# A change to a kernel

A Trainium2 kernel in raw Bass. Each change is traced through the code before it is run; then its result is given, and at the end why.

## The inputs

From the reference program:

~~~python
D_MODEL = 1024
BATCH = 1
SEQ = 256
DEPTH = 2
CTX_LEN = 256
GRID_W = 64
N_MOD = 9
D_FF = 2816
NORM_EPS = 1e-6
RWKV_HEAD = 64
D_RWKV = 3 * D_MODEL // 4
RWKV_HEADS = D_RWKV // RWKV_HEAD
DECAY_RANK = 64
ICLR_RANK = 64
GATE_RANK = 128
DECAY_SCALE = 0.606531
GN_EPS = 64e-5
D_FOURIER = D_MODEL // 4
FOURIER_GROUPS = 4
FOURIER_GROUP = D_FOURIER // FOURIER_GROUPS
D_A_IN = 3 * D_RWKV + DECAY_RANK + ICLR_RANK + GATE_RANK
D_EVEN_IN = D_A_IN + D_FOURIER
D_MIX_EVEN = D_RWKV + D_FOURIER
D_CONV = 3 * D_MODEL // 4
CONV_WIDTH = 31
POOL_WIDTHS = (2, 4, 8, 16)
D_POOL = D_MODEL // 4
POOL_GROUP = D_POOL // len(POOL_WIDTHS)
D_ODD_IN = 2 * D_CONV + D_POOL
D_MIX_ODD = D_CONV + D_POOL
DN_ALPHA = (2.0 * DEPTH) ** 0.25
DN_BETA = (8.0 * DEPTH) ** -0.25
LN_EPS = 1e-5
RG_WIDTH = D_MODEL
RG_BLOCKS = 16
RG_BLOCK = RG_WIDTH // RG_BLOCKS
CONV_W = 4
RG_C = 8.0
GLA_HEADS = 4
GLA_DK = (D_MODEL // 2) // GLA_HEADS
GLA_DV = D_MODEL // GLA_HEADS
GLA_RANK = 16
MLA_V = 128
def setup_inputs(seed=0):
    out = dict(first_inputs(seed))
    for name, value in second_inputs(seed + 1).items():
        if name != "x":
            out[name + "_2"] = value
    return out
def setup_inputs(seed=0):
    import zlib
    import numpy as np
    out = dict(_drawn_inputs(seed))
    spreads = {}
    factors = {'ctx': 3.627,
     'c_ctx': 5.616,
     'e_k_k': 6.907,
     'e_gn_w': 6.038,
     'e_gn_b': 8.0,
     'o_conv_b': 8.0,
     'o_cnorm_g': 4.989,
     'o_pool_scale': 3.985,
     'mod_b_2': 4.684,
     'conv_b_2': 8.0,
     'rg_ba_2': 31.733,
     'rg_bx_2': 8.0,
     'gla_wa2_2': 3.402,
     'gla_ba_2': 8.0,
     'gla_norm_g_2': 8.0,
     'q_norm_g_2': 8.0,
     'kv_norm_g_2': 8.0}
    for name, (base, spread) in spreads.items():
        noise = np.random.default_rng([zlib.crc32(name.encode()), seed]).standard_normal(out[name].shape)
        drawn = base * np.exp(spread * noise) if base else spread * noise
        out[name] = __import__('jax').numpy.asarray(drawn.astype(out[name].dtype))
    for name, factor in factors.items():
        out[name] = (out[name] * factor).astype(out[name].dtype)
    return out
~~~

## The kernel

This version passes the check below. Parts that the changes do not touch are left out, as marked.

~~~python
from contextlib import ExitStack
import numpy as np
import concourse.bass as bass
from concourse import mybir
ALU = mybir.AluOpType
ACT = mybir.ActivationFunctionType
AX = mybir.AxisListType
F32 = mybir.dt.float32
I32 = mybir.dt.int32
P = 128
D = 1024
DT = D // P
S = 256
FF = 2816
FT = FF // P
PAIRS = FT // 2
# ... lines 17 to 25 stand in the diff
RT = 6
ALPHA = 4.0 ** 0.25
# ... lines 28 to 39 left out
VEC_ROWS = _n
# ... lines 41 to 46 stand in the diff
    def add(name, a):
        nonlocal n
        full = np.zeros((P, a.shape[1]), np.float32)
        full[:a.shape[0]] = a
        parts.append(full)
        at[name] = (n, a.shape[1])
# ... lines 53 to 58 stand in the diff
    four_c = np.concatenate([np.kron(np.eye(2), np.cos(a)), np.kron(np.eye(2), np.sin(a))], 1) / np.sqrt(S * HD)
    b = 2 * np.pi * (np.outer(np.arange(S), np.arange(S)) % S) / S
# ... lines 61 to 90 left out
    add("causal", (np.arange(P)[None] > q[:, None]) * -1.0e30)
# ... lines 92 to 98 stand in the diff
    add("pool", np.concatenate(pool, 1))
    return np.concatenate(parts, 1).astype(np.float32), at
class Events:
    def __init__(self, names):
        self.names = names
        self.first = [0]
        for of in names:
            self.first.append(self.first[-1] + len(of))
    def after(self, chunk, name):
        return self.first[chunk] + self.names[chunk].index(name) + 1
class Chain:
    def __init__(self, eng, sem):
        self.eng, self.sem, self.n = eng, sem, 0
# ... lines 112 to 118 left out
def build(nc, t, out, table_at, stop=None):
    stop = STOP if stop is None else stop
    with ExitStack() as ctx:
        def sb(name, shape, dt=F32):
# ... lines 123 to 129 stand in the diff
        Y = sb("Y", [P, DT, 2 * S])
        ARENA = sb("ARENA", [P, AR])
        W = [sb(f"W{i}", [P, SLOT]) for i in range(2)]
        ADAW = sb("ADAW", [P, 2, GROUP, D])
        CB = sb("CB", [P, 2, D])
        JUNK = sb("JUNK", [P, D])
        SIL = sb("SIL", [P, 2, 2 * S])
        RS = sb("RS", [P, 2 * S])
        MOD = sb("MOD", [P, 5, NMOD * DT])
        GS = sb("GS", [P, 2, DT])
        HG = sb("HG", [P, 2, DT])
        SC = sb("SC", [P, 2, DT])
        PSF = ctx.enter_context(nc.psum_tensor("PS", [P, 8 * 512], F32))
        PS = [PSF[:, 512 * i:512 * (i + 1)] for i in range(8)]
# ... lines 144 to 154 left out
        PIECES = 4
# ... lines 156 to 158 left out
        def vec(name, i, n=1):
            a = VEC_AT[name] + i
            return VEC[:, a:a + n]
# ... lines 162 to 168 stand in the diff
        s_sc = sem("silu_c_ready")
        s_pre = [sem(f"first_modulation_weights_loaded{i}") for i in range(PRE)]
        s_adaw = [sem(f"modulation_rows_loaded{i}") for i in range(2)]
        s_acc = sem("modulation_group_done")
        s_junk = sem("products_thrown_away")
        s_w = [sem(f"weights_loaded{i}") for i in range(2)]
        s_mm = sem("dense_tile_done")
# ... lines 176 to 180 left out
        s_y = sem("y_ready")
        s_yl = sem("y_of_first_sequence_ready")
        s_nx = sem("normed_piece_ready")
# ... lines 184 to 188 left out
        count = {"w": 0, "t": PRE, "sums": 0}
        def big_ffn(gu, down, tiles, groups, mod, k, scale):
            sec = dict(kind="big", gu=gu.rearrange("(k p) n -> p k n", p=P), down=down.rearrange("(k p) n -> p k n", p=P),
                       T=2 * S, tiles=tiles, groups=groups, w0=count["w"], t0=count["t"], n0=0, fa0=0, fd0=0, mod=mod, k=k,
                       scale=scale)
            assert sum(tiles) % GROUP == 0 and sec["w0"] % 2 == 0
# ... lines 195 to 201 left out
        def small_ffn(gu, down, groups, mod, k, scale):
            n_ = PAIRS + 4
            sec = dict(kind="small", gu=gu.rearrange("(k p) n -> p k n", p=P), down=down.rearrange("(k p) n -> p k n", p=P),
                       T=S, groups=groups, w0=count["w"], t0=count["t"], n0=PAIRS + count["sums"], i=count["sums"] // n_,
# ... lines 206 to 237 left out
        def wide(c, kt, cols=2 * P):
            return wslot(c)[:, 0:kt * cols].rearrange("p (k n) -> p k n", k=kt)
# ... lines 240 to 291 left out
        s_ty = sem("token_sums_ready")
# ... lines 293 to 298 left out
        K_ = region(3072, [RT, S])
# ... lines 300 to 309 left out
        CN = SIL[0:2 * RT, 1, S:2 * S]
# ... lines 311 to 320 left out
        NT, TQ, CH = 2, RT // 2, 4
        UNIT = RT * 2 * HD
        AWF = ADAW[:, :, :, :].rearrange("p a b c -> p (a b c)")
        T1 = AWF[:, 0:RT * S].rearrange("p (m t) -> p m t", m=RT)
# ... lines 325 to 331 left out
        MD, ND, NO, IMD, M4I, N2I, ET2I = [unit(7 + i) for i in range(7)]
        TI, GG, UU0, UU1, KHT, BHT, VT0, VT1, AK, ARK = [unit(14 + i) for i in range(10)]
        MST, ARB_A = unit(24), unit(25)
        ARB = [ARB_A, SIL[:, :, :].rearrange("p a b -> p (a b)")[:, 0:UNIT]]
        N2, M2, P1M = M4I, ND, MD
        M4, DD, DTR, EE, ETR, ETI, EE2, ET2, ET4I, Q1, Q2 = TI, M4I, ND, MD, IMD, N2I, ND, NO, MD, IMD, ND
# ... lines 338 to 358 left out
        def part(buf, t):
# ... lines 360 to 376 stand in the diff
        s_sq2 = sem("key_squares_ready")
        s_ka = sem("rates_scaled")
        s_kd = sem("direction_keys_ready")
        s_kp = sem("key_norm_product_done")
        s_nr = sem("key_norms_ready")
        s_cn = sem("head_norms_inverted")
        s_feat = sem("features_ready")
        s_init = sem("scan_buffers_cleared")
        s_pp = [sem(f"scan_product_done{t}") for t in range(NT)]
        s_pf = [sem(f"first_product_done{t}") for t in range(NT)]
        s_vd = [sem(f"scan_vector_read{t}") for t in range(NT)]
        s_vf = [sem(f"first_product_masked{t}") for t in range(NT)]
        s_va = [sem(f"scan_scalar_read{t}") for t in range(NT)]
# ... lines 390 to 396 left out
        def scan_over(eng, seq):
            n = CH * (seq + 1) - 1
            for t in range(NT):
                eng.wait_ge(s_pp[t], e_pe.after(n, e_pe.names[n][-1]))
                eng.wait_ge(s_vd[t], e_dve.after(n, e_dve.names[n][-1]))
# ... lines 402 to 409 stand in the diff
            for f in first:
                at[f] = n
# ... lines 412 to 419 left out
        def rwkv_plan():
            w = t["e_w_in"][0].rearrange("(k p) n -> p k n", p=P)
# ... lines 422 to 435 stand in the diff
                plan.append(sec)
# ... lines 437 to 441 left out
            m["t1"] = count["t"]
            def ups(sp):
# ... lines 444 to 450 stand in the diff
                sp.wait_ge(s_mm, m["pb"]["t1"])
                sp.dma_start(GUP, t["e_g_up"][0]).then_inc(s_mix, 16)
                a, n_ = table_at["four_n"]
                sp.dma_start(YF[:, 768:2048], t["table"][:, a:a + n_ + table_at["four_c"][1]]).then_inc(s_mix, 16)
# ... lines 455 to 457 left out
        def proj_pe(pe, mm, sec, rhs, n_y=None):
            idx = sec["t0"]
            for j, (src, tiles) in enumerate(sec["chunks"]):
# ... lines 461 to 474 left out
        def rwkv_scan_pe(pe, mm, seq):
# ... lines 476 to 529 left out
            for n in range(n0, n0 + CH):
# ... lines 531 to 570 left out
                for t in range(NT):
                    pe.wait_ge(s_vd[t], e_dve.after(n, "Q1"))
                    pe.wait_ge(s_po[t], e_pool.after(n, "ET2I"))
                    products(t, 0, True, (ET2I, Q1)).then_inc(s_pp[t], 1)
                    pe.wait_ge(s_va[t], e_act.after(n, "KBT"))
# ... lines 576 to 582 stand in the diff
                    pe.wait_ge(s_va[t], e_act.after(n, "VT"))
                    products(t, 0, True, (keys(n, 0), MST), (AK, VT0)).then_inc(s_pp[t], 1)
# ... lines 585 to 599 left out
        def spread(mm, banks, done):
            for g, b in enumerate(banks):
# ... lines 602 to 604 left out
                last.then_inc(done, 1)
        def rwkv_pe(pe, mm, ph):
            m = mixers["rwkv"]
            for seq in range(2):
# ... lines 609 to 631 stand in the diff
                    w = JUNK[:, i * P:(i + 1) * P] if i < 8 else WUP_REST[:, (i - 8) * P:(i - 7) * P]
                    for j, h in enumerate((slice(0, HD), slice(HD, P))):
# ... lines 634 to 645 left out
                pe.wait_ge(s_sq2, seq + 1)
                for q in range(RT):
                    last_ = mm(PS[4][0:2 * RT, 0:S], tab("heads")[:, 2 * RT * q:2 * RT * (q + 1)], T1[:, q],
                               start=(q == 0), stop=(q == RT - 1))
# ... lines 650 to 656 stand in the diff
                rwkv_scan_pe(pe, mm, seq)
# ... lines 658 to 691 left out
            last.then_inc(s_pm, 1)
# ... lines 693 to 699 stand in the diff
                    ex, inc = (0, 1) if d == 0 else (1, 0)
                    end = inc + (HD - 1 if d == 0 else 0)
                    a = c * (HD + 1)
                    qf = Q_[d][:, qs(t)].rearrange("p m c e -> p m (c e)")
                    A(kr4(n)[:, qs(t), 0, d], qf[:, :, a + ex:a + ex + HD], ACT.Exp)
                    if seq == 1:
                        A(kr4(n)[:, qs(t), 1, d], qf[:, :, a + inc:a + inc + HD], ACT.Exp)
                    ins = A(WC[:, n % 2, qs(t), d], qf[:, :, a + end], ACT.Exp)
                ins.then_inc(s_ex[t], 1)
            def inverse_exps(t, n):
                for d in range(2):
                    c = n % CH if d == 0 else CH - 1 - n % CH
                    inc = 1 if d == 0 else 0
                    a = c * (HD + 1)
                    qf = Q_[d][:, qs(t)].rearrange("p m c e -> p m (c e)")
                    ins = A(cols4(KH)[:, qs(t), d], qf[:, :, a + inc:a + inc + HD], ACT.Exp, scale=-1.0)
                ins.then_inc(s_ex[t], 1)
# ... lines 717 to 725 stand in the diff
                    act.wait_ge(s_pp[t], e_pe.after(n, "M2"))
                    out(M2, t, 1).then_inc(s_va[t], 1)
                for t in range(NT):
                    act.wait_ge(s_pp[t], e_pe.after(n, "P1"))
# ... lines 730 to 746 left out
                for t in range(NT):
                    act.wait_ge(s_pp[t], e_pe.after(n, "VT"))
                    A(part(VT1, t), flat(t, 1, 0), ACT.Copy)
                    vt = flat(t, 1, 0).rearrange("p (q f e) -> p q f e", q=TQ, f=2)
                    for f in range(2):
# ... lines 752 to 760 stand in the diff
                for t in range(NT):
                    act.wait_ge(s_pp[t], e_pe.after(n, "GG"))
                    out(GG, t, 0).then_inc(s_va[t], 1)
# ... lines 764 to 766 left out
        def rwkv_act(act, A, link, ph):
# ... lines 768 to 771 left out
            for seq in range(2):
# ... lines 773 to 775 left out
                def tile(f):
                    nonlocal nsh
                    ps = PS[at[f] % 4][:, 0:S]
                    act.wait_ge(s_mm, at[f] + 1)
                    if f >= 20:
                        A(U_[:, f - 20], ps, ACT.Copy).then_inc(s_ev, 1)
                        return
                    act.wait_ge(s_shift, max(nsh, 1))
                    nsh += 1
                    A(ZP[:, nsh % 2, 1:S + 1], ps, ACT.Copy, scale=MU[:, 1, f:f + 1])
                    A(target(f), ps, ACT.Copy, scale=MU[:, 0, f:f + 1]).then_inc(s_ev, 1)
# ... lines 787 to 795 left out
                for i, f in enumerate(first):
# ... lines 797 to 800 left out
                    if f == 19:
                        act.wait_ge(s_shift, nsh + 1)
# ... lines 803 to 823 stand in the diff
            act.wait_ge(s_pm, 10)
            A(CN, PS[3][0:2 * RT, 0:S], ACT.Sqrt, bias=eps["gn"][0:2 * RT], scale=1.0 / HD).then_inc(s_pa, 1)
# ... lines 826 to 830 left out
        def rwkv_scan_dve(dve, V, link, seq):
# ... lines 832 to 835 left out
            def out(dst, t, s):
                return V.tensor_copy(cols4(dst)[:, qs(t)], outs(t, s))
# ... lines 838 to 857 left out
            for n in range(n0, n0 + CH):
# ... lines 859 to 878 left out
                for t in range(NT):
# ... lines 880 to 884 left out
                    masked(AK, t, 0, "strict").then_inc(s_vd[t], 1)
                for t in range(NT):
                    dve.wait_ge(s_pp[t], e_pe.after(n, "Q1"))
# ... lines 888 to 893 stand in the diff
                    two = slice(2 * (n - n0), 2 * (n - n0) + 2)
# ... lines 895 to 911 left out
                for t in range(NT):
# ... lines 913 to 921 left out
                    if lat:
# ... lines 923 to 926 left out
                        ins.then_inc(s_vd[t], 1)
# ... lines 928 to 939 stand in the diff
                G.tensor_tensor(KD[d][:, q], KD[d][:, q], K_[:, q], ALU.mult).then_inc(s_kd, 1)
            pool.wait_ge(s_kd, 2 * RT * (seq + 1))
        def rwkv_scan_pool(pool, seq):
            lat = seq == 1
# ... lines 944 to 963 left out
            def with_eye(t, n):
                pool.wait_ge(s_vf[t], e_masked.after(n, "MD"))
                G.tensor_tensor(cols4(IMD)[:, qs(t)], cols4(MD)[:, qs(t)],
# ... lines 967 to 977 stand in the diff
                        pool.wait_ge(s_pp[t], e_pe.after(n - 1, "VT"))
# ... lines 979 to 994 left out
        def rwkv_dve(dve, V, link, ph):
# ... lines 996 to 1006 left out
            for seq in range(2):
# ... lines 1008 to 1010 left out
                def tile(f):
                    nonlocal nsh
                    if f >= 20:
                        return
                    nsh += 1
                    z = ZP[:, nsh % 2]
                    o = R_[:, f] if f < 6 else K_[:, f - 6] if f < 12 else V_[:, f - 12] if f < 18 else WA if f == 18 \
                        else GD
                    dve.wait_ge(s_ev, at[f] + 1)
                    link(V.tensor_tensor(TS, z[:, 0:S], z[:, 2:S + 2], ALU.add))
                    V.tensor_tensor(o, TS, o, ALU.add).then_inc(s_shift, 1)
                    dve.wait_ge(s_shift, nsh + 1)
# ... lines 1023 to 1038 left out
                for i, f in enumerate(middle):
# ... lines 1040 to 1052 stand in the diff
                            ins = V.scalar_tensor_tensor(K_[:, q], K_[:, q], vec("e_k_k", q),
# ... lines 1054 to 1086 left out
        def proj_add(dve, V, sec, n_xa=0):
# ... lines 1088 to 1235 left out
                for j, (src, tiles) in enumerate(out["chunks"]):
# ... lines 1237 to 1364 left out
                def tile(i):
                    c, idx = sec["w0"] + i // 2, sec["t0"] + i
                    pe.wait_ge(s_w[c % 2], 32 * (c // 2 + 1))
                    pe.wait_ge(s_ev, idx - 3)
                    for k in range(DT):
                        last = mm(PS[idx % 4][:, 0:S], wide(c, DT)[:, k, (i % 2) * P:(i % 2 + 1) * P], Y[:, k, 0:S],
                                  start=(k == 0), stop=(k == DT - 1))
                    last.then_inc(s_mm, 1)
# ... lines 1373 to 1785 left out
                def exps(h):
                    act.wait_ge(s_mp, h + 1)
                    if h >= 3:
                        act.wait_ge(s_mm, done("t", h - 3))
                    for qt in range(2):
                        A(PEX[:, h % 3, SEEN[qt]], PS[h % 3][:, SEEN[qt]], ACT.Exp, bias=MXS[:, h % 3, qt:qt + 1],
                          accum_out=MXS[:, h % 3, 2 + qt:3 + qt]).then_inc(s_me, 1)
# ... lines 1793 to 1875 left out
        F = [big_ffn(f1[0], d1[0], [2, 3, 2, 3, 2, 3, 2, 3, 2, 2] + [5] * 12, [5, 5, 5, 5], 0, 2, 0.5)]
# ... lines 1877 to 1883 left out
        F += [small_ffn(fi[0, 1], fo[0, 1], [0] * 15, 2, 8, 0.5),
              small_ffn(fi[1, 0], fo[1, 0], [0] * 15, 3, 2, 0.5)]
# ... lines 1886 to 1892 stand in the diff
        assert group0 == len(ADA_GROUPS)
        chunk_uses = [used for sec in F[1:] for used in sec["groups"]]
        used_in = [u for u, used in enumerate(chunk_uses) if used]
        fetch = [[] for _ in chunk_uses]
        for g, last in enumerate(used_in[2:], 2):
# ... lines 1898 to 1903 left out
        def add(kind, *args):
            phases.append((kind, *args))
# ... lines 1906 to 1908 left out
        def sum_squares(T, scale, e, centred=False):
# ... lines 1910 to 1922 left out
        done_t = [PRE, False]
        def norm(layer, k, T, of=None):
# ... lines 1925 to 1931 stand in the diff
                add("gates", layer, 3 * k + 2, w, F[i]["T"] > S)
            add("small" if i else "big", i, n["y"], n["xa"] if i > 3 else 0)
            done_t[:] = [F[i]["t1"], i > 0]
        def deepnorm(at, then, of=None):
# ... lines 1936 to 1985 left out
        last_chunk = mixers["rwkv"]["pc"]["w0"] if stop == 1 else F[3]["w0"] if stop == 2 else 10 ** 6
        n_final = n["xa"]
# ... lines 1988 to 1997 stand in the diff
            def load_gu(sec, j, u):
                c = sec["w0"] + u
# ... lines 2000 to 2021 left out
                    for j, (src, tiles) in enumerate(sec["chunks"]):
# ... lines 2023 to 2040 left out
        def _(pool):
# ... lines 2042 to 2050 left out
            def small_ffn(sec):
                for u in range(PAIRS + 4):
                    for g, i in fetch[(PAIRS + 4) * sec["i"] + u]:
                        pool.wait_ge(s_mm, sec["t0"] + 7 * u)
# ... lines 2055 to 2061 stand in the diff
                pool.wait_ge(s_feat, seq + 1)
# ... lines 2063 to 2072 left out
        def _(pe):
# ... lines 2074 to 2079 left out
            def columns(c):
                pe.wait_ge(s_pre[c], 16)
                for q in range(PRE_COLS // P):
                    for k in range(DT):
                        last = mm(PS[c][:, 2 * q:2 * q + 2], PREW[:, c, k, q * P:(q + 1) * P], SC[:, :, k],
                                  start=(k == 0), stop=(k == DT - 1))
                last.then_inc(s_mm, 1)
            def big_ffn(sec, n_y):
# ... lines 2088 to 2118 left out
                for v in range(2 * PAIRS):
# ... lines 2120 to 2132 stand in the diff
                        last.then_inc(s_mm, 1)
# ... lines 2134 to 2229 left out
            def total(T, src, kt, n_sq, n_rs, to):
                if n_rs:
                    pe.wait_ge(s_rs, n_rs)
                for k in range(kt):
                    if k % (kt // len(n_sq)) == 0:
# ... lines 2235 to 2255 stand in the diff
                    for k in range(DT):
# ... lines 2257 to 2266 left out
        def _(act):
# ... lines 2268 to 2322 left out
            def rms(layer, k, T, n_rs, g, n_y, n_nx):
                if T > S:
                    modulated(slice(S, 2 * S), 4, k, n_nx)
                else:
                    modulated(slice(0, S), layer, k, n_nx)
            def layer_norm(n_rs, g, b, then, n_y, n_nx):
# ... lines 2329 to 2331 left out
                for i in range(PIECES):
                    act.wait_ge(s_nx, n_nx - PIECES + 1 + i)
# ... lines 2334 to 2350 stand in the diff
                elif ph[0] == "small":
                    if ph[1] == 1:
                        act.wait_ge(s_c2, 48)
# ... lines 2354 to 2371 stand in the diff
                elif ph[0] == "mix":
                    mixers[ph[1]]["act"](act, A, link, ph)
        @block.vector
        def _(dve):
            V = nc.vector
            link = Chain(dve, s_dve)
# ... lines 2378 to 2387 stand in the diff
                    if layer == 0 and tile < CTX_TILES:
                        n_ = GROUP * g + i
                        if n_:
                            dve.wait_ge(s_junk, n_)
                        V.scalar_tensor_tensor(JUNK[:, :], w, 1.0, CB[:, 1], ALU.mult, ALU.mult,
                                               accum_out=MOD[:, 4, tile + i:tile + i + 1]).then_inc(s_junk, 1)
                    c_rows = CB[:, 0] if layer < 2 else C2_ROWS if g < F[1]["group0"] else CB[:, 1]
                    ins = V.scalar_tensor_tensor(w, w, 1.0, c_rows, ALU.mult, ALU.mult,
                                                 accum_out=MOD[:, layer, tile + i:tile + i + 1])
                if part[-1] < GROUP - 1:
                    return
# ... lines 2399 to 2407 stand in the diff
                per = PRE_TILES // PRE
# ... lines 2409 to 2438 left out
                    more = sec["tiles"][v]
# ... lines 2440 to 2512 left out
                V.tensor_tensor(b["T1"], b["B12"], b["B11"], ALU.subtract).then_inc(done, 1)
# ... lines 2514 to 2611 left out
            def first_rms(layer, k, T, n_rs, g, n_y, n_nx):
                kt = DT // PIECES
                dve.wait_ge(s_rs, n_rs)
                link(V.reciprocal(RS[:, 0:T], RS[:, 0:T]))
                for i in range(0, DT, kt):
                    for s in range(2):
                        link(V.tensor_tensor(Y[:, i:i + kt, s * S:(s + 1) * S], X[:, s, i:i + kt],
# ... lines 2619 to 2631 stand in the diff
                    link(V.scalar_tensor_tensor(GS[:, s, :], MOD[:, m, 8 * (k + 1):8 * (k + 2)], 1.0, g, ALU.add,
                                                ALU.mult))
            def normed(dst, s, i):
                kt = DT // PIECES
                return V.tensor_tensor(dst, X[:, s, i:i + kt], RS[:, s * S:(s + 1) * S].unsqueeze(1)
                                       .to_broadcast([P, kt, S]), ALU.mult)
            def rms(layer, k, T, n_rs, g, n_y, n_nx):
                kt = DT // PIECES
                scales(layer, k, T, g)
                dve.wait_ge(s_rs, n_rs)
                s = T // S - 1
                link(V.reciprocal(RS[:, s * S:(s + 1) * S], RS[:, s * S:(s + 1) * S]))
                for i in range(0, DT, kt):
                    normed(Y[:, i:i + kt, s * S:(s + 1) * S], s, i).then_inc(s_nx, 1)
                if s:
                    link(V.reciprocal(RS[:, 0:S], RS[:, 0:S]))
                    for i in range(0, DT, kt):
                        link(normed(Y[:, i:i + kt, 0:S], 0, i))
                    for j in range(DT):
                        ins = V.tensor_scalar(Y[:, j, 0:S], Y[:, j, 0:S], GS[:, 0, j:j + 1],
                                              MOD[:, layer, 8 * k + j:8 * k + j + 1], ALU.mult, ALU.add)
                    ins.then_inc(s_yl, 1)
# ... lines 2654 to 2661 left out
            def layer_norm(n_rs, g, b, then, n_y, n_nx):
# ... lines 2663 to 2673 left out
                kt = DT // PIECES
# ... lines 2675 to 2680 stand in the diff
                    big_ffn(F[args[0]], args[1])
# ... lines 2682 to 2702 left out
    table, table_at = constant_table()
# ... lines 2704 to 2718 left out
    laid["ada_rows"] = np.concatenate([by_rows[layer][tile:tile + GROUP].transpose(1, 0, 2).reshape(P, GROUP * D)
                                       for layer, tile in ADA_GROUPS], 0)
# ... lines 2721 to 2728 left out
~~~

## The check

Each version is built for the chip and then run in the instruction-level simulator with its race detector on. The run must end, and the outputs must be finite and agree with the reference within bounds. A version can fail by a data race, a semaphore race, a deadlock, NaN or inf, wrong values, a read of memory that it has not written, or a refusal by the build. The simulator fills memory that was never written with NaN and refuses most reads of bytes that still belong to an earlier tile.

## Change 1, to the kernel above

~~~diff
--- before.py
+++ after.py
@@ -17,9 +17,10 @@
 NMOD = 9
 MT = NMOD * D // P
 PRE = 4
-PRE_COLS = 512
+PRE_COLS = 256
 PRE_TILES = PRE * PRE_COLS // P
 GROUP = 4
+HEAD = 2
 CTX_TILES = 5 * D // P
 SLOT = FT * 2 * P
 HD = 64
@@ -41,6 +42,7 @@
 AR = 16384
 ADA_GROUPS = [(0, tile) for tile in range(PRE_TILES, MT, GROUP)]
 ADA_GROUPS += [(layer, tile) for layer in range(1, 4) for tile in range(0, MT, GROUP)]
+HEAD_TILES = PRE_TILES + HEAD * GROUP
 LAYER_GROUPS = [sum(of <= layer for of, _ in ADA_GROUPS) for layer in range(4)]
 def constant_table():
     parts, at, n = [], {}, 0
@@ -53,6 +55,8 @@
         n += a.shape[1]
     add("ident", np.eye(P))
     add("ones", np.ones((P, P)))
+    add("eps", np.tile(np.array([[1e-6, 64e-5, 1e-5 / ALPHA ** 2, 1e-5, 1.0, 0.0, np.pi / 2]]), (P, 1)))
+    at["early"] = (0, n)
     half = np.kron(np.eye(2), np.ones((HD, HD)))
     add("half", half)
     a = 2 * np.pi * np.outer(np.arange(HD), np.arange(HD)) / HD
@@ -92,7 +96,6 @@
     head = (np.arange(RT * P) // HD)[:, None] == np.arange(2 * RT)[None, :]
     add("heads", head.reshape(RT, P, 2 * RT).transpose(1, 0, 2).reshape(P, RT * 2 * RT))
     add("spread", head.T)
-    add("eps", np.tile(np.array([[1e-6, 64e-5, 1e-5 / ALPHA ** 2, 1e-5, 1.0, 0.0, np.pi / 2]]), (P, 1)))
     at["resident"] = (0, n)
     add("four_n", four_n)
     add("four_c", four_c)
@@ -123,7 +126,7 @@
             return ctx.enter_context(nc.sbuf_tensor(name, shape, dt))
         def sem(name):
             return ctx.enter_context(nc.semaphore(name))
-        ncols = table_at["resident"][1]
+        ncols, early = table_at["resident"][1], table_at["early"][1]
         CT = sb("CT", [P, ncols])
         VEC = sb("VEC", [P, VEC_ROWS])
         X = sb("X", [P, 2, DT, S])
@@ -162,7 +165,9 @@
         ident, ones = tab("ident"), tab("ones")
         eps = {e: tab("eps")[:, k:k + 1] for k, e in enumerate(("rms", "gn", "ln", "rms2", "one", "zero", "halfpi"))}
         s_vec = sem("vectors_loaded")
-        s_tab = sem("table_loaded")
+        s_tab = sem("first_of_table_loaded")
+        s_rest = sem("rest_of_table_loaded")
+        s_head = [sem(f"first_modulation_rows_loaded{i}") for i in range(HEAD)]
         s_x = sem("x_loaded")
         s_cb = sem("c_rows_loaded")
         s_c2 = sem("second_c_rows_loaded")
@@ -360,17 +365,18 @@
             return buf[:, t * TQ * P:(t + 1) * TQ * P]
         PE_EV = ["N2", "M2", "M4", "P1", "DD", "DTR", "EE", "ETR", "EE2", "ET2", "ET4", "AKK", "Q1", "KBT", "Q2", "VT", "TI",
                  "GG", "UU"]
-        DVE_EV = ["N2", "N2I", "M4I", "DTR", "ETR", "ET2", "ET4I", "AK", "Q1", "TI"]
+        DVE_EV = ["N2", "N2I", "M4I", "DTR", "ETR", "ET2", "ET4I", "AK", "Q1", "Q2", "TI"]
         NCH = 2 * CH
         is_lat = [n >= CH for n in range(NCH)]
         e_pe = Events([PE_EV + (["ST", "Y"] if lat else ["ST"]) for lat in is_lat])
         e_dve = Events([DVE_EV + (["UU0", "STA", "ST", "Y"] if lat else ["STA", "ST"]) for lat in is_lat])
-        e_act = Events([["M2", "P1", "DD", "EE", "EE2", "KBT", "VT", "Q2", "GG", "UU1"]] * NCH)
+        e_act = Events([["M2", "P1", "DD", "EE", "EE2", "KBT", "VT", "GG", "UU1"]] * NCH)
         e_first = Events([["B0", "A0"]] * NCH)
         e_masked = Events([["MD", "ND"]] * NCH)
         e_exp = Events([["E12", "E3"]] * NCH)
         e_pool = Events([["KR", "KBH", "IMD", "VC", "ETI", "ET2I"]] * NCH)
         s_mix = sem("mixer_weights_loaded")
+        s_ahead = sem("second_front_weights_loaded")
         s_shift = sem("tile_shifted")
         s_tanh = sem("tanh_ready")
         s_scan = sem("decay_scanned")
@@ -402,8 +408,13 @@
                 eng.wait_ge(s_va[t], e_act.after(n, "UU1"))
                 eng.wait_ge(s_po[t], e_pool.after(n, "ET2I"))
         FRONT = [([18, 6, 7], [8, 9, 10, 11, 12, 13], [14, 15, 16, 17]),
-                 ([18, 19, 6, 7], [8, 9, 10, 11, 0, 1], [2, 3, 4, 5, 12, 13, 14, 15, 16, 17, 20, 21])]
-        SPREAD_AFTER = [1, 0]
+                 ([18, 19, 6, 7], [8, 9, 10, 11, 0, 1], [2, 3, 4, 5, 20, 21, 12, 13, 14, 15, 16, 17])]
+        FRONT_CHUNKS = [[1, 2, 4, 2, 4], [2, 4, 2, 2, 2, 2, 2, 4]]
+        WAHEAD = X[:, 1].rearrange("p a b -> p (a b)").rearrange("p (k n) -> p k n", k=DT)
+        LAST_CHUNK = 14
+        def shifted(seq, f):
+            done = sum(g < 20 for of in FRONT[0] for g in of) if seq else 0
+            return done + [g for of in FRONT[seq] for g in of if g < 20].index(f) + 2
         def front_at(seq, t0):
             first, middle, last = FRONT[seq]
             at, n = {}, t0
@@ -422,14 +433,14 @@
             def front(seq):
                 at, end = front_at(seq, count["t"])
                 first, middle, last = FRONT[seq]
-                tiles = first + middle + last
+                tiles = (first + middle + last)[2 * seq:]
                 chunks, ends = [], []
-                while tiles:
-                    n_ = 1 if seq == 0 and tiles[0] == 18 else 2
+                for n_ in FRONT_CHUNKS[seq]:
                     a = tiles[0] * P
                     chunks.append((w[:, :, a:a + n_ * P], list(range(n_))))
                     ends.append(at[tiles[n_ - 1]] + 1)
                     tiles = tiles[n_:]
+                assert (count["w"] + len(chunks)) % 2 == 0
                 sec = dict(kind="proj", chunks=chunks, w0=count["w"], t0=count["t"], t1=end, ends=ends, at=at)
                 count["w"] += len(chunks)
                 count["t"] = end
@@ -444,7 +455,12 @@
                 sp.wait_ge(s_acc, F[1]["group0"])
                 sp.dma_start(JUNK[:, :], t["e_ups"][:, 0:D]).then_inc(s_mix, 16)
                 sp.dma_start(WUP_REST, t["e_ups"][:, D:2 * RT * P]).then_inc(s_mix, 16)
+            def ahead(sp):
+                a = FRONT[1][0][0] * P
+                for ks in (slice(0, DT // 2), slice(DT // 2, DT)):
+                    sp.dma_start(WAHEAD[:, ks], w[:, ks, a:a + 2 * P]).then_inc(s_ahead, 16)
             m["pa"]["after"] = {1: ups}
+            m["pa"]["then"] = ahead
             m["pb"]["first"] = lambda sp: scan_over(sp, 0)
             m["pc"]["first"] = lambda sp: scan_over(sp, 1)
             def then(sp):
@@ -576,7 +592,7 @@
                     pe.wait_ge(s_po[t], e_pool.after(n, "VC"))
                     turned(t, 1, 0, VC).then_inc(s_pp[t], 1)
                 for t in range(NT):
-                    pe.wait_ge(s_va[t], e_act.after(n, "Q2"))
+                    pe.wait_ge(s_vd[t], e_dve.after(n, "Q2"))
                     products(t, 0, False, (ETI, Q2)).then_inc(s_pp[t], 1)
                 for t in range(NT):
                     pe.wait_ge(s_vd[t], e_dve.after(n, "TI"))
@@ -609,23 +625,27 @@
                 sec = m["pa" if seq == 0 else "pb"]
                 at = sec["at"]
                 first, middle, last = FRONT[seq]
-                order = first + middle + last
+                order = (first + middle + last)[2 * seq:]
                 off = S if seq == 0 else 0
                 def tile(f):
-                    n_ = order.index(f)
-                    j, q = ((n_ + 1) // 2, (n_ + 1) % 2) if seq == 0 and n_ else divmod(n_, 2)
-                    if seq == 0:
-                        j, q = (0, 0) if n_ == 0 else (1 + (n_ - 1) // 2, (n_ - 1) % 2)
-                    c = sec["w0"] + j
-                    pe.wait_ge(s_w[c % 2], 32 * (c // 2 + 1))
+                    if f in order:
+                        j, q = 0, order.index(f)
+                        while q >= FRONT_CHUNKS[seq][j]:
+                            q -= FRONT_CHUNKS[seq][j]
+                            j += 1
+                        c = sec["w0"] + j
+                        pe.wait_ge(s_w[c % 2], 32 * (c // 2 + 1))
+                        w = wide(c, DT, sec["chunks"][j][0].shape[2])
+                    else:
+                        q, w = FRONT[1][0].index(f), WAHEAD
+                        if q == 0:
+                            pe.wait_ge(s_ahead, 32)
+                            pe.wait_ge(s_yl, PIECES + 1)
                     pe.wait_ge(s_ev, at[f] - 3)
-                    cols = sec["chunks"][j][0].shape[2]
-                    if seq == 1 and n_ == 0:
-                        pe.wait_ge(s_yl, 1)
                     for k in range(DT):
-                        if seq == 0 and n_ == 0 and k % (DT // PIECES) == 0:
+                        if seq == 0 and f == FRONT[0][0][0] and k % (DT // PIECES) == 0:
                             pe.wait_ge(s_y, ph[2] - PIECES + 1 + k // (DT // PIECES))
-                        last_ = mm(PS[at[f] % 4][:, 0:S], wide(c, DT, cols)[:, k, q * P:(q + 1) * P], Y[:, k, off:off + S],
+                        last_ = mm(PS[at[f] % 4][:, 0:S], w[:, k, q * P:(q + 1) * P], Y[:, k, off:off + S],
                                    start=(k == 0), stop=(k == DT - 1))
                     last_.then_inc(s_mm, 1)
                 def up(i):
@@ -650,7 +670,7 @@
                 last_.then_inc(s_kp, 1)
                 for i, f in enumerate(last):
                     tile(f)
-                    if i == SPREAD_AFTER[seq]:
+                    if i == 0:
                         pe.wait_ge(s_cn, seq + 1)
                         spread(mm, (5, 6, 7), s_kp)
                 pe.wait_ge(s_ev, sec["t1"])
@@ -693,7 +713,7 @@
             pe.wait_ge(s_zo, 1)
             pe.wait_ge(s_pa, 5)
             proj_pe(pe, mm, m["pc"], lambda i: lambda k: ZO[:, k] if k < RT else FO[:, k - RT])
-        def rwkv_scan_act(act, A, seq):
+        def rwkv_scan_act(act, A, seq, first):
             def exps(t, n):
                 for d in range(2):
                     c = n % CH if d == 0 else CH - 1 - n % CH
@@ -717,9 +737,11 @@
             def out(dst, t, s):
                 return A(cols4(dst)[:, qs(t)], outs(t, s), ACT.Copy)
             n0 = CH * seq
-            for t in range(NT):
-                exps(t, n0)
-                inverse_exps(t, n0)
+            if first:
+                for t in range(NT):
+                    exps(t, n0)
+                    inverse_exps(t, n0)
+                return
             for n in range(n0, n0 + CH):
                 more = n + 1 < n0 + CH
                 for t in range(NT):
@@ -752,9 +774,6 @@
                         for g in range(2):
                             ins = A(cols4(VT0)[half(g), qs(t), f], vt[half(f), :, g], ACT.Copy)
                     ins.then_inc(s_va[t], 1)
-                for t in range(NT):
-                    act.wait_ge(s_pp[t], e_pe.after(n, "Q2"))
-                    out(Q2, t, 0).then_inc(s_va[t], 1)
                 if more:
                     for t in range(NT):
                         inverse_exps(t, n + 1)
@@ -803,21 +822,24 @@
                         A(GD, GD, ACT.Sigmoid).then_inc(s_tanh, 1)
                 for i, f in enumerate(middle):
                     tile(f)
-                    if f == 11:
-                        n_keys = nsh
+                    if i == 4:
+                        act.wait_ge(s_shift, shifted(seq, 11))
+                    if i >= 4:
+                        for q in range(3 * (i - 4), 3 * (i - 4) + 3):
+                            ins = A(T1[:, q], K_[:, q], ACT.Square, scale=vec("e_k_k", q))
+                    if i == 5:
+                        ins.then_inc(s_sq2, 1)
                     up(2 * i)
                     up(2 * i + 1)
-                act.wait_ge(s_shift, n_keys + 1)
-                for q in range(RT):
-                    ins = A(T1[:, q], K_[:, q], ACT.Square, scale=vec("e_k_k", q))
-                ins.then_inc(s_sq2, 1)
-                for i, f in enumerate(last):
+                act.wait_ge(s_kp, 4 * seq + 1)
+                A(CN, PS[4][0:2 * RT, 0:S], ACT.Sqrt).then_inc(s_nr, 1)
+                for f in last:
+                    if f == LAST_CHUNK:
+                        act.wait_ge(s_mm, at[f])
+                        act.wait_ge(s_scan, 12 * (seq + 1))
+                        rwkv_scan_act(act, A, seq, True)
                     tile(f)
-                    if i == 0:
-                        act.wait_ge(s_kp, 4 * seq + 1)
-                        A(CN, PS[4][0:2 * RT, 0:S], ACT.Sqrt).then_inc(s_nr, 1)
-                act.wait_ge(s_scan, 12 * (seq + 1))
-                rwkv_scan_act(act, A, seq)
+                rwkv_scan_act(act, A, seq, False)
                 scan_over(act, seq)
             act.wait_ge(s_pd, 3)
             A(PT2, YO, ACT.Square).then_inc(s_pa, 1)
@@ -888,6 +910,9 @@
                     dve.wait_ge(s_po[t], e_pool.after(n, "ETI"))
                     out(Q1, t, 0).then_inc(s_vd[t], 1)
                 for t in range(NT):
+                    dve.wait_ge(s_pp[t], e_pe.after(n, "Q2"))
+                    out(Q2, t, 0).then_inc(s_vd[t], 1)
+                for t in range(NT):
                     dve.wait_ge(s_pp[t], e_pe.after(n, "TI"))
                     out(TI, t, 0).then_inc(s_vd[t], 1)
                 if lat and n - n0 < 3:
@@ -928,12 +953,10 @@
         def rwkv_keys_pool(pool, seq):
             at = mixers["rwkv"]["pa" if seq == 0 else "pb"]["at"]
             G = nc.gpsimd
-            before = 0 if seq == 0 else sum(f < 20 for of in FRONT[0] for f in of)
-            order = [f for of in FRONT[seq] for f in of if f < 20]
             for i in range(2 * RT):
                 d, q = divmod(i, RT)
                 pool.wait_ge(s_ev, at["up", i] + 2)
-                pool.wait_ge(s_shift, before + order.index(6 + q) + 2)
+                pool.wait_ge(s_shift, shifted(seq, 6 + q))
                 G.tensor_scalar(KD[d][:, q], KA[d][:, q], vec("e_k_a", q), OKA[:, q:q + 1], ALU.mult, ALU.add)\
                     .then_inc(s_ka, 1)
                 pool.wait_ge(s_ka, 2 * RT * seq + i + 1)
@@ -967,11 +990,14 @@
                                 tab("eye64").unsqueeze(1).unsqueeze(1).to_broadcast([P, TQ, 2, HD]), ALU.add)\
                     .then_inc(s_po[t], 1)
             n0 = CH * seq
+            if lat:
+                pool.wait_ge(s_shift, shifted(seq, 5))
             for t in range(NT):
                 keys(t, n0)
                 inverse_keys(t, n0)
             for t in range(NT):
                 with_eye(t, n0)
+            pool.wait_ge(s_shift, shifted(seq, 17))
             for n in range(n0, n0 + CH):
                 for t in range(NT):
                     if n > n0:
@@ -1040,13 +1066,12 @@
                     tile(f)
                     up(2 * i)
                     up(2 * i + 1)
+                dve.wait_ge(s_nr, seq + 1)
+                link(V.tensor_scalar(CN, CN, 1e-12, None, ALU.max))
+                V.reciprocal(CN, CN).then_inc(s_cn, 1)
                 for i, f in enumerate(last):
                     tile(f)
                     if i == 0:
-                        dve.wait_ge(s_nr, seq + 1)
-                        link(V.tensor_scalar(CN, CN, 1e-12, None, ALU.max))
-                        V.reciprocal(CN, CN).then_inc(s_cn, 1)
-                    if i == SPREAD_AFTER[seq] + 1:
                         dve.wait_ge(s_kd, 12 * (seq + 1))
                         dve.wait_ge(s_kp, 4 * (seq + 1))
                         for q in range(RT):
@@ -1886,7 +1911,7 @@
         mixers["mla"] = mla_plan()
         F += [small_ffn(fi[1, 1], fo[1, 1], [0] * 15, 3, 8, 0.5)]
         ends = [e for sec in plan for e in sec["ends"]]
-        group0 = 0
+        group0 = HEAD
         for sec in F:
             sec["group0"] = group0
             group0 += sum(sec["groups"]) + sum(sec.get("tiles", ())) // GROUP
@@ -1925,7 +1950,7 @@
             n_rs = sum_squares(T, 1.0 / D, "rms")
             if of:
                 add("first_sums", of)
-            n["nx"] += PIECES if n["y"] else 0
+            n["nx"] += PIECES
             add("rms", layer, 3 * k, T, n_rs, vec("norm_g", 24 * layer + 8 * k, 8), bump("y"), n["nx"])
         def feed(i, layer, k, w):
             if i:
@@ -1988,10 +2013,22 @@
         block = ctx.enter_context(nc.Block())
         @block.sync
         def _(sp):
-            sp.dma_start(X[:, :, :, :].rearrange("p s k n -> p (s k n)"), t["xT"]).then_inc(s_x, 16)
-            for c in range(PRE):
+            def columns(c):
                 sp.dma_start(PREW[:, c].rearrange("p k n -> p (k n)"), t["ada_columns"][c * P:(c + 1) * P, :])\
                     .then_inc(s_pre[c], 16)
+            def first_rows(g):
+                sp.dma_start(ADAW[:, g].rearrange("p a b -> p (a b)"), t["ada_rows"][g * P:(g + 1) * P, :])\
+                    .then_inc(s_head[g], 16)
+            sp.dma_start(VEC[:, :], t["vectors"]).then_inc(s_vec, 16)
+            for i, name in enumerate(("c", "c_ctx")):
+                sp.dma_start(CB[:, i], t[name].to_broadcast([P, D])).then_inc(s_cb, 16)
+            first_rows(0)
+            columns(0)
+            sp.dma_start(X[:, :, :, :].rearrange("p s k n -> p (s k n)"), t["xT"]).then_inc(s_x, 16)
+            first_rows(1)
+            for c in range(1, PRE):
+                columns(c)
+            sp.dma_start(CT[:, early:ncols], t["table"][:, early:ncols]).then_inc(s_rest, 16)
             def free(c):
                 if c >= 2:
                     sp.wait_ge(s_mm, ends[c - 2])
@@ -2055,7 +2092,7 @@
                         row_tile(g, i)
             pool.wait_ge(s_mm, PRE)
             pool.dma_start(C2_ROWS, t["c_2"].to_broadcast([P, D])).then_inc(s_c2, 16)
-            for g in range(F[1]["group0"]):
+            for g in range(HEAD, F[1]["group0"]):
                 rows(g)
             for seq in range(2):
                 rwkv_keys_pool(pool, seq)
@@ -2120,13 +2157,15 @@
                     c = w0 + v // 2
                     w = big_blocks(c)
                     pe.wait_ge(s_w[c % 2], 32 * (c // 2 + 1))
+                    if v == 1:
+                        pe.wait_ge(s_y, n_y)
                     for p in FIRST_ORDER if v == 0 else ORDER:
                         left, right, b = PRODUCT[p]
                         waits(v, p)
                         for q in range(2):
                             for k in range(4):
                                 if v == 0 and q == 0 and p < 3 and k % 2 == 0:
-                                    pe.wait_ge(s_y, n_y - PIECES + 2 * p - 1 + k // 2)
+                                    pe.wait_ge(s_yl, 2 * p - 1 + k // 2)
                                 last = mm(block_bank(b, q), w[left][:, k, q * P:(q + 1) * P], YS[v % 2][right][:, k],
                                           start=(k == 0 and p not in (2, 5)), stop=(k == 3),
                                           skip_group_check=p in (2, 5))
@@ -2235,21 +2274,21 @@
                         pe.wait_ge(s_sq, n_sq[k // (kt // len(n_sq))])
                     last = mm(to[:, 0:T], ones, src[:, k, 0:T], start=(k == 0), stop=(k == kt - 1))
                 last.then_inc(s_ns, 1)
-            pe.wait_ge(s_tab, 16)
             pe.wait_ge(s_sc, 1)
             columns(0)
-            columns(1)
+            pe.wait_ge(s_tab, 16)
             first = True
             for ph in phases:
                 if ph[0] == "big":
+                    pe.wait_ge(s_rest, 16)
                     big_ffn(F[ph[1]], ph[2])
                 elif ph[0] == "small":
                     small_ffn(F[ph[1]], ph[2])
                 elif ph[0] == "sum":
                     total(*ph[1:])
                     if first:
-                        columns(2)
-                        columns(3)
+                        for c in range(1, PRE):
+                            columns(c)
                         first = False
                 elif ph[0] == "xsum":
                     pe.wait_ge(s_rs, ph[2])
@@ -2334,17 +2373,16 @@
                     for j in range(i * DT // PIECES, (i + 1) * DT // PIECES):
                         ins = A(X[:, 0, j], X[:, 0, j], ACT.Identity, bias=b[:, j:j + 1], scale=g[:, j:j + 1])
                     ins.then_inc(s_xa, 1)
-            act.dma_start(VEC[:, :], t["vectors"]).then_inc(s_vec, 16)
-            act.dma_start(CT[:], t["table"][:, 0:ncols]).then_inc(s_tab, 16)
-            for i, name in enumerate(("c", "c_ctx")):
-                act.dma_start(CB[:, i], t[name].to_broadcast([P, D])).then_inc(s_cb, 16)
+            act.dma_start(CT[:, 0:early], t["table"][:, 0:early]).then_inc(s_tab, 16)
             act.wait_ge(s_vec, 16)
             A(SC[:, 0, :], vec("c", 0, DT), ACT.Silu)
             A(SC[:, 1, :], vec("c_ctx", 0, DT), ACT.Silu).then_inc(s_sc, 1)
+            act.wait_ge(s_cb, 32)
+            A(CB[:, :], CB[:, :], ACT.Silu).then_inc(s_sc, 1)
             act.wait_ge(s_tab, 16)
-            first = True
             for ph in phases:
                 if ph[0] == "big":
+                    act.wait_ge(s_rest, 16)
                     act.wait_ge(s_c2, 16)
                     A(C2_ROWS, C2_ROWS, ACT.Silu).then_inc(s_sc, 1)
                     big_ffn(F[ph[1]])
@@ -2354,18 +2392,13 @@
                         A(CB[:, :], CB[:, :], ACT.Silu).then_inc(s_sc, 1)
                     small_ffn(F[ph[1]], ph[3])
                 elif ph[0] == "rms":
-                    if ph[6] > PIECES:
-                        rms(*ph[1:])
+                    rms(*ph[1:])
                 elif ph[0] == "layer_norm":
                     layer_norm(*ph[1:])
                 elif ph[0] == "squares":
                     squares(*ph[1:])
                 elif ph[0] == "root":
                     root(*ph[1:])
-                    if first:
-                        act.wait_ge(s_cb, 32)
-                        A(CB[:, :], CB[:, :], ACT.Silu).then_inc(s_sc, 1)
-                        first = False
                 elif ph[0] == "do":
                     if ph[2]:
                         ph[2](act, A, link)
@@ -2378,10 +2411,12 @@
             def ada(g, part=range(GROUP)):
                 layer, tile = ADA_GROUPS[g]
                 g1 = F[1]["group0"] + 2
-                if part[0] == 0 and g < g1:
-                    dve.wait_ge(s_adaw[g % 2], 16 * (g // 2 + 1))
+                if g < HEAD:
+                    dve.wait_ge(s_head[g], 16)
+                elif part[0] == 0 and g < g1:
+                    dve.wait_ge(s_adaw[g % 2], 16 * ((g - HEAD) // 2 + 1))
                 elif g >= g1:
-                    whole = (g1 + 1 - g % 2) // 2
+                    whole = (g1 - HEAD + 1 - g % 2) // 2
                     dve.wait_ge(s_adaw[g % 2], 16 * (whole + GROUP * ((g - g1) // 2) + GROUP))
                 for i in part:
                     w = ADAW[:, g % 2, i]
@@ -2399,9 +2434,17 @@
                 ins.then_inc(s_acc, 1)
                 if g + 1 in LAYER_GROUPS:
                     dve.wait_ge(s_acc, g + 1)
-                    a = PRE_TILES if layer == 0 else 0
+                    a = HEAD_TILES if layer == 0 else 0
                     for m, b in ((0, MT), (4, CTX_TILES)) if layer == 0 else ((layer, MT),):
                         link(V.tensor_tensor(MOD[:, m, a:b], MOD[:, m, a:b], bias(layer)[:, a:b], ALU.add))
+            def head():
+                dve.wait_ge(s_sc, 2)
+                for g in range(HEAD):
+                    ada(g)
+                dve.wait_ge(s_acc, HEAD)
+                for m in (0, 4):
+                    of = MOD[:, m, PRE_TILES:HEAD_TILES]
+                    link(V.tensor_tensor(of, of, bias(0)[:, PRE_TILES:HEAD_TILES], ALU.add))
             def bias(layer):
                 return vec("ada_b", MT * layer, MT) if layer < 2 else vec("mod_b_2", MT * (layer - 2), MT)
             def first_mods():
@@ -2619,13 +2662,13 @@
                                              RS[:, s * S:(s + 1) * S].unsqueeze(1).to_broadcast([P, kt, S]), ALU.mult))
                 first_mods()
                 scales(layer, k, T, g)
+                V.tensor_scalar(GS[:, 1, :], GS[:, 1, :], 1.0, None, ALU.mult).then_inc(s_nx, PIECES)
                 for i in range(0, DT, kt):
-                    for s, m in ((0, layer), (1, 4)):
-                        for j in range(i, i + kt):
-                            y = Y[:, j, s * S:(s + 1) * S]
-                            ins = V.tensor_scalar(y, y, GS[:, s, j:j + 1], MOD[:, m, 8 * k + j:8 * k + j + 1],
-                                                  ALU.mult, ALU.add)
-                    ins.then_inc(s_y, 1)
+                    for j in range(i, i + kt):
+                        y = Y[:, j, 0:S]
+                        ins = V.tensor_scalar(y, y, GS[:, 0, j:j + 1], MOD[:, layer, 8 * k + j:8 * k + j + 1],
+                                              ALU.mult, ALU.add)
+                    ins.then_inc(s_yl, 1)
                 dve.wait_ge(s_y, n_y)
             def scales(layer, k, T, g):
                 for s, m in ((0, layer), (1, 4))[:T // S]:
@@ -2675,6 +2718,7 @@
                 for i in range(0, DT, kt):
                     normed(X[:, 0, i:i + kt], 0, i).then_inc(s_nx, 1)
             dve.wait_ge(s_vec, 16)
+            head()
             for ph in phases:
                 kind, args = ph[0], ph[1:]
                 if kind == "big":
~~~

### Trace

1. Hunks in order.
   - PRE_COLS goes from 512 to 256, so PRE_TILES goes from 16 to 8. HEAD=2 and HEAD_TILES=16 are new.
   - "eps" moves ahead in the table, with an "early" prefix. New semaphores are s_rest, s_head and s_ahead.
   - The Q2 event moves from ACT to DVE.
   - FRONT is reordered, FRONT_CHUNKS packs the weights, and WAHEAD is laid over X[:, 1]. `shifted` and LAST_CHUNK are added.
   - `front` and PE `tile` are rewritten, `ahead` is added, and the spread now follows the first "last" tile.
   - ACT issues its first exps before tile 14. Squares move to middle i=4,5. CN is taken before the last tiles. Pool waits are split.
   - group0 starts at HEAD. n["nx"] always grows. sp starts the first loads.
   - Big PE waits on s_yl, then on s_y at v=1. Columns 1..3 come after the first sum. ACT runs the first rms. DVE gains `head()`, and first_rms increments s_nx by PIECES.

2. Table. ident 128, ones 128 and eps 7 give early = 263 columns. ACT loads CT[:, 0:263] on s_tab and sp loads CT[:, 263:ncols] on s_rest. ident, ones and eps lie in the first part. PE and ACT wait `s_rest, 16` before the big phase. DVE and Pool table reads shown (masks, eye64) lie in the scan, behind PE and ACT events that follow that wait. Closed.

3. Group counts. Layer 0 tiles 8,12,..,68 give 16 groups where there were 14, so the total is 16+54 = 70. The sections used 68, and group0 now starts at 2, so `assert group0 == len(ADA_GROUPS)` holds. F[0] takes 84/4+20 = 41 groups, so F[1] starts at 43 and g1=45. For g=2 the row wait is 16·1, and for g=3 also 16·1. `whole` is (43+1-0)//2 = 22 for even g (2..44), and 43//2 = 21 for odd g (3..43). Both match.

4. Who writes MOD 0..15 before `scales` with k=0? Columns give tiles 0..7 (4 banks × 2). `head()` gives 8..15 after s_sc 2 and s_head, and adds the bias to both m=0 and m=4. The layer end adds bias from 16 on, so nothing is added twice or missed. s_junk counts 4g+i from g=0, over tiles 8..39, without a gap.

5. Does moving columns(1) overwrite the first sum's bank? Columns 0 and 1 stood before the sum and 2 and 3 after it, in PS[0..3]. The sum must therefore already have used another bank for both sides to survive. With PRE_COLS 256, q=0,1 writes only columns 0..3.

6. First rms. ACT's modulated reads Y[:, :, S:2S], GS[:, 1] and MOD[:, 4]. DVE's Y writes are linked and scales is linked. Then `V.tensor_scalar(GS[:, 1, :] ...).then_inc(s_nx, PIECES)` raises s_nx from 0 to 4, and n_nx is now 4, so ACT waits at 1,2,3,4. Would an increment of 4 on a compute instruction be refused? The Trainium skill's overview, under Key Constraints, gives 1 for compute semaphores, and every other compute increment printed is 1. No printed line shows a builder check, so this stays a small doubt. After that DVE writes only the 0:S half, disjoint from ACT's half.

7. Big PE at v=0: p=1 waits s_yl 1,2 and p=2 waits 3,4. Each piece holds two k tiles, and DVE increments after each, so these match sequence 0. Can PE read sequence 1 directly before s_y? DVE does `dve.wait_ge(s_y, n_y)` before it forms the sums, and at v=1 PE itself waits n_y. The `waits(v, p)` body that covers the other v=0 products is left out.

8. s_yl later: four from the first rms and one from the next give 5, and PE waits PIECES+1 = 5. Correct.

9. WAHEAD: 8·256 = 2048 columns, exactly X[:, 1]. Is X[:, 1] still being read? Normed s=1 reads it and increments s_nx, ACT then increments s_y, PE waits on it for pa's first tile, and sp's load of pa's last chunk waits on s_mm two chunks back. `ahead` runs after pa's loads if "then" is served as for pb. The context residual has no printed later reader. PE waits s_ahead 32, both DMAs in full. Unseen aliases of X[:, 1] cannot be judged.

10. Chunks.
    - Seq 0 is 18 | 6,7 | 8-11 | 12,13 | 14-17.
    - Seq 1 from index 2 is 6,7 | 8-11 | 0,1 | 2,3 | 4,5 | 20,21 | 12,13 | 14-17. All are contiguous.
    - Four tiles take 8·512 = 4096 of SLOT 5632. The assert forces an even end, so every four-tile chunk (positions 2 and 4, then 1 and 7) lands in slot 1.
    - Slot 0 is free once tile 13 is done, and ACT's `act.wait_ge(s_mm, at[f])` at f=14 orders exactly that.
    - The RWKV fronts now use 13 chunks against 18, so pc starts on the other slot. Generic waits use c % 2. Left-out scratch in later mixers is not decidable here.

11. `shifted(0,11)`: index 6 plus 2 is 8, and the seventh tile makes s_shift 8. `shifted(1,5)`: 13+13+2 = 28, where tile 5 is the 27th. Pool takes the R keys only after 28, and VC only after tile 17. Squares at i=4,5 cover q 0..2 and 3..5, all ready after tile 11.

12. Can the front deadlock? ACT squares, PE heads product (s_kp 4seq+1), ACT root (s_nr), DVE CN (s_cn), PE tile(last[0]) and spread (s_kp 4seq+4). DVE needs tile(last[0]) and s_kd, and both precede. ACT at 14 waits s_scan 12(seq+1), all from the middle ups. No cycle.

13. Q2. The DVE code order AK, Q1, Q2, TI matches DVE_EV. PE waits DVE Q2 before the TI product overwrites bank s=0. Q2 is ND, whose earlier EE2 use by PE precedes the Q2 product. ACT lost its wait on pp Q2, yet it waits pp VT, which is later in PE's list, before inverse_exps writes KH. The Trainium skill says matmuls complete in program order, so the old ordering survives. VT is evacuated from s=1, apart from DVE's bank.

14. Weighing. The riskiest new access is the early exps over buffers shared with weight slot 0, closed by `act.wait_ge(s_mm, at[f])` together with the parity assert. The X[:, 1] load is closed through s_y and s_mm. What remains is the increment of 4 and unseen aliasing. The forecast is that the version passes.

Verdict before the run: it passes the check (chance of passing: 75 in 100).

### Result

The version failed with a data race.

~~~text
RaceCondition: Single-core race (core 0)
READ(Y) without proper synchronization with prior op WRITE(Y) which is DVE instruction #39, but this READ is only synchronized with DVE instructions through #38.
Prior Instruction I-20645 : DVE TensorScalarPtr out=[dt.float32@Y_set:[[4096, 128], [1, 256]]] in=[dt.float32@Y_set:[[4096, 128], [1, 256]], dt.float32@GS_set:[[16, 128], [1, 1]], dt.float32@MOD_set:[[360, 128], [1, 1]]] op0=AluOpType.mult reverse0=False op1=AluOpType.add reverse1=False apply_transpose=False is_tensor_scalar_addr=False is_scalar_tensor_tensor=False is_tensor_tensor_scan=False negate_second_output=False 
Current Instruction I-20657 : DVE TensorTensor out=[dt.float32@ARENA_set+15360:[[16384, 128], [1, 512]]] in=[dt.float32@Y_set+128:[[4096, 128], [512, 4], [1, 128]], dt.float32@Y_set:[[4096, 128], [512, 4], [1, 128]]] op=AluOpType.subtract  update:S[token_sums_ready]++1
~~~

## Trying a fix

The race lies inside DVE. Prior I-20645, DVE #39, is the first `V.tensor_scalar(y, y, GS[:, 0, ...])` of `first_rms`; current I-20657 subtracts two 128-column blocks of sequence 0 in Y and raises token_sums_ready. `dve.wait_ge(s_y, n_y)` stands between them. The change moved the DVE increments from s_y to s_yl, so s_y now counts ACT's work on sequence 1. ACT starts it after the GS copy's `then_inc(s_nx, PIECES)`, directly before #39, which fits order through #38 only. The line that set it off is `ins.then_inc(s_yl, 1)`. DVE must also wait for its four s_yl pieces. At the end of `first_rms` one wait covers every sum and holds back neither PE nor ACT. The printed `rms` and `big_ffn` waits show no second such slip.

~~~diff
--- before.py
+++ after.py
@@ -2670,4 +2670,5 @@
                                               ALU.mult, ALU.add)
                     ins.then_inc(s_yl, 1)
+                dve.wait_ge(s_yl, PIECES)
                 dve.wait_ge(s_y, n_y)
             def scales(layer, k, T, g):
~~~

`first_rms` raises s_yl once for each of four pieces, from zero, so a wait for PIECES covers all eight sequence-0 writes before the sums read them. ACT's half stays covered by s_y. The awaited increments stand earlier in DVE's own stream, so no deadlock can arise, and the fifth increment comes later. The remaining risk is a fault further on, in the early exponentials, the weights laid over X or the rearranged front chunks, which this early race could have hidden. Chance of passing: 77 in 100.

The patched version passed the check.

The run confirms that the wait cures the race and that nothing else fails the check; the patched version was not run on a chip. The wait gives up no part of the change. "holds back neither PE nor ACT" is loose for PE, whose products of sums follow DVE's. The remark on `big_ffn` rests partly on left-out lines. A wait for `s_yl` before the first sum in DVE's `big_ffn` would serve too.

## Why change 1 failed

The Trainium skill's VectorE page gives the rule: the DRAIN does not make a same-engine read after write safe. Before the change, each piece's last sequence 1 write followed its sequence 0 writes and raised `s_y`, which covered both. Harm on a chip is unclear: one intervening DVE operation removed the measured staleness, and tiles 4..7 are written between tile 3 and the read. That is a measurement, not a guarantee.

The trace in hindsight. Step 7 went wrong. It says "DVE does `dve.wait_ge(s_y, n_y)` before it forms the sums" and takes this as cover for direct reads of sequence 1. It did not ask whether that wait covers DVE's own sequence 0 writes, although step 6 had established that DVE writes that half after the `s_nx` increment. Step 8 counted `s_yl` only for PE.

Step 6's doubt about an increment of `PIECES` on a compute instruction was no fault for this check: the patched version keeps it. Step 14 named the early exponentials over weight slot 0 as riskiest, whereas the removed same-engine cover was the exposed place. The recounted numbers hold: 70 groups, 13 front chunks against 18, and 28 for `shifted(1,5)`.

To carry over. When a change moves an engine's increment to another semaphore, or hands part of its work to another engine, recheck every wait that stays on the old semaphore, including the writer's own wait before it reads its results back.
